# A change to a kernel

A Trainium2 kernel in Tile. Each change is traced through the code before it is run; then its result is given, and at the end why.

## The inputs

From the reference program:

~~~python
D_MODEL = 1024
BATCH = 1
SEQ = 512
DEPTH = 2
N_MIXERS = 2
SB_HEADS = 16
SB_HEAD_DIM = D_MODEL // SB_HEADS
Q_BLOCK = 128
D_RNN = (D_MODEL * 5) // 4
LRU_BLOCKS = 10
LRU_BLOCK_W = D_RNN // LRU_BLOCKS
CONV_W = 4
LRU_C = 8.0
D_FF = ((8 * D_MODEL // 3 + 127) // 128) * 128
N_SUB = 3
MACARON_W = 0.5
EPS = 1e-6
N_SB_LAYERS = (DEPTH + 1) // 2
N_LRU_LAYERS = DEPTH // 2
HEAD_DIM = 64
ROPE_THETA = 10000.0
RMS_EPS = 1e-6
N_BRANCH = 3
A_HEADS = 6
A_WIDTH = A_HEADS * HEAD_DIM
A_BLOCK = 256
A_TOPK = 3
A_QCHUNK = 32
B_HEADS = 6
B_WIDTH = B_HEADS * HEAD_DIM
B_KV_DIM = HEAD_DIM
B_TOPK = 256
B_IDX_HEADS = 4
B_IDX_DIM = HEAD_DIM
B_QCHUNK = 128
C_GROUPS = ((128, 1), (512, 4), (2048, 16))
C_SLOTS = 4
C_HEADS = C_SLOTS * len(C_GROUPS)
C_WIDTH = C_SLOTS * HEAD_DIM
C_BLOCK = 128
IN_WIDTH = sum(IN_SPLITS)
IN_OFFSETS = tuple(int(o) for o in np.cumsum(IN_SPLITS)[:-1])
_drawn_inputs = setup_inputs
def setup_inputs(seed=0):
    out = dict(first_inputs(seed))
    for name, value in second_inputs(seed + 1).items():
        if name != "x":
            out[name + "_2"] = value
    return out
def setup_inputs(seed=0):
    import zlib
    import numpy as np
    out = dict(_drawn_inputs(seed))
    spreads = {}
    factors = {'lru_b_r': 5.628, 'norm_g_2': 5.272, 'final_norm_g_2': 2.808}
    for name, (base, spread) in spreads.items():
        noise = np.random.default_rng([zlib.crc32(name.encode()), seed]).standard_normal(out[name].shape)
        drawn = base * np.exp(spread * noise) if base else spread * noise
        out[name] = jnp.asarray(drawn.astype(out[name].dtype))
    for name, factor in factors.items():
        out[name] = (out[name] * factor).astype(out[name].dtype)
    return out
~~~

## The kernel

This version passes the check below. Parts that the changes do not touch are left out, as marked.

~~~python
import contextlib
import heapq
import numpy as np
import concourse.bass as bass
from concourse import mybir
import concourse._compat as _compat
def _warn_once_fixed(msg, *args, **kwargs):
    pass
_compat.warn_once_per_call_stack = _warn_once_fixed
_compat.log.warn_once_per_call_stack = _warn_once_fixed
try:
    bass.log.warn_once_per_call_stack = _warn_once_fixed
except Exception:
    pass
F32 = mybir.dt.float32
F32R = mybir.dt.float32r
I32 = mybir.dt.int32
AF = mybir.ActivationFunctionType
OP = mybir.AluOpType
S = 512
D = 1024
KD = 8
DFF = 2816
KF = 22
DR = 1280
KR = 10
HD = 64
NEG = -1.0e30
FILL = -3.0e38
PICK = -3.3e38
O_AQ, O_AK, O_AV, O_AG = 0, 384, 768, 1152
O_BQ, O_BK, O_BV, O_BG = 1536, 1920, 1984, 2048
O_IQ, O_IK, O_IW = 2432, 2688, 2752
O_CQ, O_CK, O_CV, O_CG, O_MG = 2756, 3524, 4292, 5060, 5316
ROPE = np.concatenate([np.r_[16 * q:16 * q + 16, 32 + 16 * q:48 + 16 * q] for q in range(2)])
def span(a, n=128):
    return np.arange(a, a + n)
def ropecols(*starts):
    return np.concatenate([s + ROPE for s in starts])
def _each(br, *names):
    return [f"{n}{br}{m}" for m in range(KD) for n in names]
HYBRID_ORDER = (
    "idx vab aqk0 aqk1 ag0 aqk2 ag1 ag2 cv0 cqk00 cqk01 cg0 cg1 cv1 mg00 br00 mg01 br01 cqk10 mg02 br02 mg03 br03 "
    "cqk11 mg04 br04 bq0 mg05 br05 cqk20 mg06 br06 bq1 cqk21 mg07 br07 bq2 bg0 bg1 bg2").split()
HYBRID_ORDER += _each(2, "mg") + _each(2, "br") + _each(1, "mg") + _each(1, "br") + [f"out{m}" for m in range(KD)]
PAIRS = "A0 A1 A2 C00 C01 C10 C11 B0 C20 C21 B1 B2".split()
def segments():
    segs = []
    def ffn(l, i, mods):
        gu = [("ffn_w_gu", (l, i), span(128 * f + (DFF if u else 0))) for f in range(KF) for u in (0, 1)]
        jobs = [("gu0", gu[:3], KD)]
        jobs += [(f"gu{j}", [gu[j]], KD) for j in range(3, 2 * KF)]
        jobs += [(f"dn{m}", [("ffn_w_down", (l, i), span(128 * m))], KF) for m in range(KD)]
        segs.append((f"ffn{l}{i}", jobs, mods))
    def mod(l, s, j, a, b):
        return ((l, s, j), a, b)
    ffn(0, 0, [mod(0, 0, 2, 0.0, 0.15), mod(0, 1, 1, 0.15, 0.3), mod(0, 1, 0, 0.3, 0.45), mod(0, 1, 2, 0.45, 0.6),
               mod(0, 2, 1, 0.68, 0.78), mod(0, 2, 0, 0.78, 0.88), mod(0, 2, 2, 0.88, 0.98)])
    def q(p):
        return ("sb_w_qkv", (0,), span(128 * p))
    def k(p):
        return ("sb_w_qkv", (0,), span(D + 128 * p))
    jobs = []
    jobs.append(("v0", [("sb_w_qkv", (0,), span(2 * D, 512))], KD))
    for p in range(8):
        jobs.append((f"qk{p}", [q(p), k(p)], KD))
        if p == 2:
            jobs.append(("v1", [("sb_w_qkv", (0,), span(2 * D + 512, 512))], KD))
    for part in range(2):
        jobs += [(f"wo{part}{m}", [("sb_w_o", (0,), span(128 * m))], range(4 * part, 4 * part + 4)) for m in range(KD)]
    segs.append(("sb", jobs, []))
    ffn(0, 1, [mod(1, 0, 1, 0.05, 0.35), mod(1, 0, 0, 0.35, 0.65), mod(1, 0, 2, 0.65, 0.95)])
    ffn(1, 0, [mod(1, 1, 1, 0.02, 0.2), mod(1, 1, 0, 0.2, 0.4), mod(1, 1, 2, 0.4, 0.6),
               mod(1, 2, 1, 0.68, 0.78), mod(1, 2, 0, 0.78, 0.88), mod(1, 2, 2, 0.88, 0.98)])
    def xb(n):
        return ("lru_w_in", (0,), span(DR + 128 * n))
    jobs = [("xb0", [xb(n) for n in range(4)], KD)]
    order = ["xb4", "ri0", "ri1", "xb5", "ri2", "xb6", "ri3", "ri4", "xb7", "ri5", "xb8", "ri6", "ri7", "xb9", "ri8",
             "ga0", "ri9", "ga1"] + [f"ga{n}" for n in range(2, KR)]
    for o in order:
        n = int(o[2:])
        if o[:2] == "xb":
            jobs.append((o, [xb(n)], KD))
        elif o[:2] == "ga":
            jobs.append((o, [("lru_w_in", (0,), span(128 * n))], KD))
        else:
            jobs.append((o, [("lru_w_r", (0, n), span(0)), ("lru_w_i", (0, n), span(0))], 1))
    wo = [("lru_w_out", (0,), span(128 * m)) for m in range(KD)]
    jobs.append(("wo0", wo[:4], KR))
    jobs += [(f"wo{m}", [wo[m]], KR) for m in range(4, KD)]
    segs.append(("lru", jobs, []))
    ffn(1, 1, [])
    for l in range(2):
        def w(cols):
            return ("w_in_2", (l,), cols)
        jobs = []
        ab = np.concatenate([span(O_AV, 384), span(O_BV, 64), span(O_IW, 4), np.full(60, -1)])
        jobs.append(("idx", [w(ropecols(O_BK, O_IK)), w(ropecols(O_IQ, O_IQ + 64)), w(ropecols(O_IQ + 128, O_IQ + 192))], KD))
        jobs.append(("vab", [w(ab)], KD))
        todo = {}
        for p in range(3):
            todo[f"aqk{p}"] = [w(ropecols(O_AQ + 128 * p, O_AQ + 128 * p + 64)), w(ropecols(O_AK + 128 * p, O_AK + 128 * p + 64))], KD
            todo[f"bq{p}"] = [w(ropecols(O_BQ + 128 * p, O_BQ + 128 * p + 64))], KD
            todo[f"ag{p}"] = [w(span(O_AG + 128 * p))], KD
            todo[f"bg{p}"] = [w(span(O_BG + 128 * p))], KD
            for q in range(2):
                o = 256 * p + 128 * q
                todo[f"cqk{p}{q}"] = [w(ropecols(O_CQ + o, O_CQ + o + 64)), w(ropecols(O_CK + o, O_CK + o + 64))], KD
        for q in range(2):
            todo[f"cv{q}"] = [w(span(O_CV + 256 * q, 256 + 256 * q))], KD
            todo[f"cg{q}"] = [w(span(O_CG + 128 * q))], KD
        for br, (name, kt) in enumerate((("w_br_a_2", 3), ("w_br_b_2", 3), ("w_br_c_2", 2))):
            for m in range(KD):
                todo[f"mg{br}{m}"] = [w(span(O_MG + D * br + 128 * m))], KD
                todo[f"br{br}{m}"] = [(name, (l,), span(128 * m))], kt
        for m in range(KD):
            todo[f"out{m}"] = [("w_out_2", (l,), span(128 * m))], KD
        jobs = jobs[:2] + [(n,) + todo[n] for n in HYBRID_ORDER[2:]]
        segs.append((f"hy{l}", jobs, []))
    return segs
def rows_of(job):
    return range(job[2]) if isinstance(job[2], int) else job[2]
def layout(segs):
    slots, chunk_span = [], []
    for name, jobs, mods in segs:
        a = len(slots)
        for job in jobs:
            for kt in rows_of(job):
                for arr, ix, cols in job[1]:
                    n = len(cols) // 128
                    assert len(slots) % n == 0, (name, job[0])
                    for j in range(n):
                        slots.append((arr, ix, kt, cols[128 * j:128 * j + 128]))
        chunk_span.append((a / 8, len(slots) / 8))
    while len(slots) % 8:
        slots.append(None)
    entries = [("mod", (0, 0, 1), kt) for kt in range(KD)] + [("mod", (0, 0, 0), kt) for kt in range(KD)]
    at = {}
    for (name, jobs, mods), (a, b) in zip(segs, chunk_span):
        for vec, f0, f1 in mods:
            for kt in range(KD):
                c = int(a + (b - a) * (f0 + (f1 - f0) * (kt + 0.5) / KD))
                at.setdefault(c, []).append(("mod", vec, kt))
    for c in range(len(slots) // 8):
        entries.append(("w", slots[8 * c:8 * c + 8]))
        entries += at.get(c, [])
    return entries
def pack(entries, arrays, n=None):
    entries = entries[:n]
    out = np.zeros((len(entries), 128, 1024), np.float32)
    for i, e in enumerate(entries):
        if e[0] == "mod":
            (l, s, j), kt = e[1], e[2]
            c0 = (s * 3 + j) * D
            out[i] = arrays["mod_w"][l, 128 * kt:128 * kt + 128, c0:c0 + D]
            continue
        for j, t in enumerate(e[1]):
            if t is None:
                continue
# ... lines 160 to 164 left out
            keep = cols >= 0
            n_ = int(keep.sum())
            if n_ and (cols[:n_] == cols[0] + np.arange(n_)).all():
                out[i, :, 128 * j:128 * j + n_] = m[:, cols[0]:cols[0] + n_]
# ... lines 169 to 171 left out
VECS = {}
# ... lines 173 to 177 left out
NVEC = _n
def pack_vecs(a):
    cols = [a["c"].reshape(-1), a["mod_b"].reshape(-1), a["norm_g"].reshape(-1), a["final_norm_g"].reshape(-1),
            a["norm_g_2"].reshape(-1), a["final_norm_g_2"].reshape(-1), a["lru_conv_w"].reshape(-1),
            a["lru_conv_b"].reshape(-1), a["lru_b_r"].reshape(-1), a["lru_b_i"].reshape(-1), a["lru_lambda"].reshape(-1)]
    return np.ascontiguousarray(np.concatenate(cols).reshape(NVEC, 128).T)
# ... lines 184 to 200 left out
    for s in range(4):
        sel[s, (s // 2) * 128 + (s % 2) * 64:(s // 2) * 128 + (s % 2) * 64 + 64] = 1.0
    return {
        "k_ident": ident,
        "k_rope": np.concatenate([rc, rs], 1),
        "k_mask": np.concatenate([zero, causal, prev, causal, sub, sel], 1),
        "k_stick": np.concatenate([zero, stick], 1),
    }
CONST_SHAPES = {"k_ident": (128, 128), "k_rope": (128, 1024), "k_mask": (128, 1152), "k_stick": (128, 512)}
class Gen:
    def __init__(self, it):
        self.it = it
        self.done = False
class Kern:
    NSLOT = 76
    RAW = 4
    PAIRS_IN = 3
    FILL = 6, 6
    PACE = {"A": 7.0, "B": 8.0, "C0": 7.0, "C1": 7.0, "C2": 7.0}
    AHEAD = 4
    BANKS = {"mm": 4, "z": 2, "T": 1, "o": 1}
    def __init__(self, tc, io, upto=None):
        self.tc, self.nc, self.io = tc, tc.nc, io
        self.upto = upto
        self.vt = 0.0
        self.heap = []
        self.seq = 0
        self.uid = 0
        self.live = dict.fromkeys(self.BANKS, 0)
        self.lines = {t: [] for t in self.BANKS}
    def spawn(self, it, delay=0.0):
        g = Gen(it)
        if delay <= 0:
            self.step(g)
        else:
            self.seq += 1
            heapq.heappush(self.heap, (self.vt + delay, self.seq, g))
        return g
    def step(self, g):
        try:
            d = next(g.it)
        except StopIteration:
            g.done = True
            return
        self.seq += 1
        heapq.heappush(self.heap, (self.vt + d, self.seq, g))
    def pump(self):
        while self.heap and self.heap[0][0] <= self.vt:
            _, _, g = heapq.heappop(self.heap)
            self.step(g)
    def drain(self, cond=lambda: False):
        while self.heap and not cond():
            self.vt = max(self.vt, self.heap[0][0])
            _, _, g = heapq.heappop(self.heap)
            self.step(g)
    def need(self, cond):
        self.pump()
        if not cond():
            self.drain(cond)
        assert cond()
    def name(self, base):
        self.uid += 1
        return f"{base}_{self.uid}"
    def t(self, base="t", cols=512, dt=F32):
        return self.arena.tile([128, cols], dt, name=self.name(base), tag="t", bufs=self.NSLOT)
    def wide(self):
        return self.arena.tile([128, 1664], F32R, name=self.name("wide"), tag="wide", bufs=4)
    def tiny(self, base="s", cols=16, dt=F32):
        return self.small.tile([128, cols], dt, name=self.name(base), tag="s", bufs=40)
    def bank(self, tag):
        self.need(lambda: self.live[tag] < self.BANKS[tag])
        self.live[tag] += 1
        return self.psum.tile([128, 512], F32, name=self.name(tag), tag=tag, bufs=self.BANKS[tag])
    def get(self, tag):
        me = object()
        line = self.lines[tag]
        line.append(me)
        while line[0] is not me or self.live[tag] >= self.BANKS[tag]:
            yield 0.2
        line.pop(0)
        return self.bank(tag)
    def rel(self, tag, n=1):
        self.live[tag] -= n
    def mm(self, out, lhsT, rhs, start, stop, cost=None):
        if cost is None:
            n = 1
            for x in rhs.shape[1:]:
                n *= x
            cost = max(0.119, n * 0.00042)
            if lhsT.dtype == F32:
                cost = max(0.23, n * 0.00168)
        self.nc.tensor.matmul(out, lhsT, rhs, start=start, stop=stop, skip_group_check=True)
        self.vt += cost
    def transpose(self, out, in_):
        self.nc.tensor.transpose(out, in_, self.ident[:in_.shape[0], :in_.shape[0]])
        self.vt += 0.119
    def split(self, src, base="h", engine=None):
        h = self.t(base + "H", dt=F32R)
        self.nc.scalar.copy(h, src)
        l = self.t(base + "L", dt=F32R)
        (engine or self.nc.vector).tensor_tensor(l, src, h.bitcast(F32), OP.subtract)
        return h, l
    def stream_init(self, entries):
        self.entries = entries
        self.e_dma = 0
        self.e_conv = 0
        self.raws = {}
        self.parts = {}
        self.slot = 0
        self.w_conv = 0
        self.acc = {}
        self.full = set()
        self.pool_low = 0.0
        self.pool_credit = 0.0
    def stream_dma(self):
        while self.e_dma < len(self.entries) and self.e_dma < self.e_conv + self.RAW:
            raw = self.wpool.tile([128, 1024], F32, name=self.name("raw"), tag="raw", bufs=self.RAW)
            self.nc.sync.dma_start(raw, self.io["ws"][self.e_dma])
            self.raws[self.e_dma] = raw
            self.e_dma += 1
    def stream_step(self):
# ... lines 322 to 325 left out
        if e[0] == "mod":
# ... lines 327 to 329 left out
            c = self.cact[:, kt:kt + 1]
            for j, a in enumerate(self.acc[vec]):
                w = raw[:, 512 * j:512 * j + 512]
                if kt == 0:
# ... lines 334 to 338 left out
        else:
            for j in range(2):
                w = raw[:, 512 * j:512 * j + 512]
                h = self.wpool.tile([128, 512], F32R, name=self.name("wh"), tag="wh", bufs=self.AHEAD + 1)
                l = self.wpool.tile([128, 512], F32R, name=self.name("wl"), tag="wl", bufs=self.AHEAD + 1)
                self.nc.scalar.copy(h, w)
                self.pool_credit += self.pool_low
                eng = nc.vector
                if self.pool_credit >= 1.0:
# ... lines 348 to 354 left out
    def ahead(self, c):
        while self.w_conv < c + 1 + self.AHEAD and self.e_conv < len(self.entries):
            self.stream_step()
    def take(self, n):
        c, o = divmod(self.slot, 4)
        self.ahead(c)
        self.parts.pop(c - 1, None)
        self.slot += n
        h, l = self.parts[c]
        return h[:, 128 * o:128 * (o + n)], l[:, 128 * o:128 * (o + n)]
    def job(self, name):
        j = self.jobs.pop(0)
        assert j[0] == name, (j[0], name)
        return j
    def proj(self, name, mov, tag="mm"):
        job = self.job(name)
        n = len(job[1])
        rows = list(rows_of(job))
        ps = [self.bank(tag) for _ in range(n)]
        for i, kt in enumerate(rows):
            xh, xl = mov(kt)
            for j in range(n):
                wh, wl = self.take(1)
                self.mm(ps[j], wh, xh, i == 0, False)
                self.mm(ps[j], wh, xl, False, False)
                self.mm(ps[j], wl, xh, False, i == len(rows) - 1)
                self.pump()
        return ps
    def proj_tok(self, name, stat, banks):
        job = self.job(name)
        n = len(job[1][0][2])
        for kt in range(KD):
            wh, wl = self.take(n // 128)
            for b in range(4):
                out, first = banks[b]
                sh, sl = stat(kt, b)
                self.mm(out, sh, wh, first and kt == 0, False)
                self.mm(out, sh, wl, False, False)
                self.mm(out, sl, wh, False, kt == KD - 1)
                self.pump()
    def mod_mm(self, vec, ps, col):
        a = self.acc.pop(vec)
        for m in range(KD):
            self.mm(ps[:, col + m:col + m + 1], a[m // 4][:, 128 * (m % 4):128 * (m % 4) + 128], self.ones[:, 0:1], col + m == 0, True)
            yield
    def mod_end(self, vec, ps, m=0):
        l, s, j = vec
        nc = self.nc
        if vec not in self.mods:
            self.mods[vec] = self.modp.tile([128, 8], F32, name=self.name("mod"), tag="mod", bufs=10)
        n = ps.shape[1]
        out = self.mods[vec][:, m:m + n]
        nc.vector.tensor_tensor(out, ps, self.vec("mod_b", 8 * (9 * l + 3 * s + j) + m, n), OP.add)
        if j == 1:
            nc.vector.scalar_tensor_tensor(out, out, 1.0, self.vec("norm_g", 8 * (3 * l + s) + m, n), OP.add, OP.mult)
        elif j == 2:
            nc.vector.tensor_scalar(out, out, 1.0, 1.0 if s == 1 else 0.5, OP.add, OP.mult)
    def mod_vec(self, vec):
        ps = self.bank("T")
        a = self.acc.pop(vec)
        for m in range(KD):
            self.mm(ps[:, m:m + 1], a[m // 4][:, 128 * (m % 4):128 * (m % 4) + 128], self.ones[:, 0:1], m == 0, True)
        self.mod_end(vec, ps[:, 0:8])
        self.rel("T")
    def vec(self, name, a=0, n=None):
        o, w = VECS[name]
        return self.vecs[:, o + a:o + a + (w - a if n is None else n)]
    def square(self, m):
        nc = self.nc
        for key in range(2 if self.twice else 1):
            q = self.t("sq" if m == 0 else "sqt")
            if key:
                nc.scalar.activation(q, self.x[m], AF.Square, scale=self.vec("final_norm_g", m, 1))
            elif m == KD - 1 or self.quick:
                nc.scalar.activation(q, self.x[m], AF.Square)
            else:
                nc.gpsimd.tensor_tensor(q, self.x[m], self.x[m], OP.mult)
            if m == 0:
                self.sq[key] = q
            elif m == KD - 1:
                self.sq[key, "last"] = q
            else:
                nc.gpsimd.tensor_tensor(self.sq[key], self.sq[key], q, OP.add)
    def colsum(self, ps, col, tile, first):
        for b in range(4):
            self.mm(ps[:, col + b:col + b + 1], tile[:, 128 * b:128 * b + 128], self.ones[:, 0:1], first and b == 0, True)
    def rsqrt(self, v):
        nc = self.nc
        i = self.tiny("ri", 4, I32)
        nc.vector.tensor_scalar(i, v.bitcast(I32), 1, None, OP.logical_shift_right)
        y = self.tiny("ry", 4)
        nc.vector.tensor_scalar(y.bitcast(I32), i, -1.0, float(0x5F3759DF), OP.mult, OP.add)
        t = self.tiny("rt", 4)
        for _ in range(3):
            nc.vector.tensor_tensor(t, y, y, OP.mult)
            nc.vector.scalar_tensor_tensor(t, t, -0.5, v, OP.mult, OP.mult)
            nc.vector.scalar_tensor_tensor(y, t, 1.5, y, OP.add, OP.mult)
        return y
    def spread(self, y, tag):
        d = self.t("diag")
        for b in range(4):
            self.nc.vector.tensor_scalar(d[:, 128 * b:128 * b + 128], self.ident, y[:, b:b + 1], None, OP.mult)
        ps = self.bank(tag)
        return d, ps
    def spread_mm(self, d, ps):
        for b in range(4):
            self.mm(ps[:, 128 * b:128 * b + 128], self.ones, d[:, 128 * b:128 * b + 128], b == 0, True)
    def mean_eps(self, st):
        v = self.tiny("v", 4)
        self.nc.vector.tensor_scalar(v, st, 1.0 / D, 1e-6, OP.mult, OP.add)
        return v
# ... lines 466 to 471 left out
        for _ in range(self.FILL[0]):
# ... lines 473 to 479 left out
        for _ in range(self.FILL[1]):
# ... lines 481 to 494 left out
        def fill():
            yield from self.mod_mm(scale, ps, 0)
            yield from self.mod_mm(shift, ps, 8)
# ... lines 498 to 510 left out
    def last_norm(self):
        nc = self.nc
        st, (y,) = self.stats()
        self.rel("z")
        d, bc = self.spread(y, "o")
        self.spread_mm(d, bc)
        g = self.vec("final_norm_g_2")
        for m in range(KD):
            o = self.t("out")
            nc.vector.scalar_tensor_tensor(o, self.x[m], g[:, m:m + 1], bc, OP.mult, OP.mult)
            nc.sync.dma_start(self.io["out"][m], o)
        self.rel("o")
# ... lines 523 to 538 left out
    def whole(self, m):
        nc = self.nc
        self.square(m)
        if self.gain is not None:
# ... lines 543 to 549 left out
            d = self.dram.tile([128, 512], F32, name=self.name("xd"), tag="xd", bufs=2 * KD)
            nc.sync.dma_start(d, self.x[m])
            self.xd.append(d)
    def hmov(self, kt):
        return self.h[kt]
    def ffn(self, l, i):
        nc = self.nc
        s = 2 * i
        act = {}
        wide = [self.wide() for _ in range(4)]
        low = [wide[f // 3][:, 512 * (f % 3):512 * (f % 3) + 512] for f in range(12)]
        def evac(f, g, u):
            sg = self.t("sg")
            nc.scalar.activation(sg, g, AF.Silu)
            yield 0.7
            a = self.t("a")
            nc.vector.tensor_tensor(a, sg, u, OP.mult)
            self.rel("mm", 2)
            yield 0.8
            h = self.t("aH", dt=F32R)
            nc.scalar.copy(h, a)
            yield 0.8
            lo = low[f] if f < 12 else self.t("aL", dt=F32R)
            nc.vector.tensor_tensor(lo, a, h.bitcast(F32), OP.subtract)
            act[f] = (h, lo)
        g, u, nxt = self.proj("gu0", self.hmov)
        self.spawn(evac(0, g, u))
        j = 3
        while j < 2 * KF:
            g = nxt
            u, = self.proj(f"gu{j}", self.hmov)
            self.spawn(evac(j // 2, g, u))
            j += 1
            if j < 2 * KF:
                nxt, = self.proj(f"gu{j}", self.hmov)
                j += 1
        self.h = None
        def mov(kt):
            self.need(lambda: kt in act)
            return act[kt]
        gate = self.mod_of((l, s, 2))
        for m in range(KD):
            ps, = self.proj(f"dn{m}", mov)
            nc.vector.scalar_tensor_tensor(self.x[m], ps, gate[:, m:m + 1], self.x[m], OP.mult, OP.add)
            self.rel("mm")
            self.whole(m)
    def mod_of(self, vec):
        if vec not in self.mods:
            self.mod_vec(vec)
        return self.mods[vec]
    def stack_q(self, h, l):
        out = []
        for e in range(2):
            t = self.t("qs", dt=F32R)
            self.nc.sync.dma_start(t[0:64, :].bitcast(F32), h[64 * e:64 * e + 64, :].bitcast(F32))
            self.nc.sync.dma_start(t[64:128, :].bitcast(F32), h[64 * e:64 * e + 64, :].bitcast(F32))
            out.append(t)
        lo = self.t("ql", dt=F32R)
        self.nc.sync.dma_start(lo[0:64, :].bitcast(F32), l[64:128, :].bitcast(F32))
        return list(zip(out, (l, lo)))
    def stack_k(self, h, l):
        out = []
        for e in range(2):
            t = self.t("ks", dt=F32R)
            self.nc.sync.dma_start(t[0:64, :].bitcast(F32), h[64 * e:64 * e + 64, :].bitcast(F32))
            self.nc.sync.dma_start(t[64:128, :].bitcast(F32), l[64 * e:64 * e + 64, :].bitcast(F32))
            out.append(t)
        return out
    def score(self, z, q, k, qs, ks, first):
        self.mm(z, q[0][:, qs], k[:, ks], first, False)
        self.mm(z, q[1][0:64, qs], k[0:64, ks], False, True)
    def join(self, out, ps, e, view=lambda ap: (ap, ap)):
        nc = self.nc
        tmp = self.t("jt")
        a, b = 64 * e, 64 - 64 * e
        nc.scalar.copy(tmp[a:a + 64, :], ps[b:b + 64, :])
        yield 0.8
        nc.vector.tensor_tensor(out(a), tmp[a:a + 64, :], ps[a:a + 64, :], OP.add)
        self.rel("o")
        yield 0.8
    def evac_t(self, ps, moves):
        nc = self.nc
        def dst(t, o, n, step):
            if n == 1 or step == 1:
                return t[:, 128 * o:128 * (o + n)]
            v = t[:, 128 * o:128 * (o + step * (n - 1) + 1)]
            ap = [list(q) for q in v.ap]
            return bass.AP(tensor=v.tensor, offset=v.offset, ap=[ap[0], [128 * step, n], [1, 128]])
        def src(c, n, step):
            v = ps[:, c:c + 128 * n]
            return v if n == 1 or step == 1 else v.rearrange("p (n k) -> p n k", n=n)
# ... lines 641 to 646 left out
    def pack_pair(self, e, o):
        return [[(e, 0), (e, 2)], [(e, 3)], [(e, 1), (o, 1)], [(o, 0), (o, 2)], [(o, 3)]]
    def causal_evac(self, ps, pack):
        moves = []
        c = 0
        for head, b in pack:
            if head not in self.pt:
                self.pt[head] = [self.wide(), self.wide()]
                self.left[head] = 4
            moves.append((c, b + 1, self.pt[head], b, 3))
            c += 128 * (b + 1)
        return self.evac_t(ps, moves)
    def causal_pv(self, head, v):
        ps = yield from self.get("o")
        pt = self.pt.pop(head)
        for kt in range(4):
            for part in range(2):
                self.mm(ps[:, 128 * kt:512], v(kt), pt[part][:, 512 * kt:512 * kt + 512 - 128 * kt], kt == 0 and part == 0, True)
        return ps
    def stick(self):
        nc = self.nc
        mask = self.t("stick")
        nc.sync.dma_start(mask, self.io["k_stick"])
        V = {}
        def v_evac(group, ps):
            for b in range(4):
                for j in range(2):
                    V[2 * group + j, b] = vt = self.t("v", dt=F32R)
                    v4 = vt.rearrange("p (h a d) -> p h a d", h=4, a=2)
                    src = ps[b][:, 256 * j:256 * j + 256].rearrange("p (h d) -> p h d", h=4)
                    nc.scalar.copy(v4[:, :, 0, :], src)
                    yield 0.4
                    nc.vector.tensor_tensor(v4[:, :, 1, :], src, v4[:, :, 0, :].bitcast(F32), OP.subtract)
                    yield 0.4
                self.rel("mm")
        def stat(kt, b):
            return self.h[kt][0][:, 128 * b:128 * b + 128], self.h[kt][1][:, 128 * b:128 * b + 128]
        heads, O, outs = {}, {}, {}
        self.pt, self.left = {}, {}
        queue = []
        def qk_evac(p, qp, kp):
            qh = self.t("qH", dt=F32R)
            nc.scalar.copy(qh, qp)
            yield 0.7
            ql = self.t("qL", dt=F32R)
            nc.vector.tensor_tensor(ql, qp, qh.bitcast(F32), OP.subtract)
            self.rel("mm")
            kh = self.t("kH", dt=F32R)
            nc.scalar.copy(kh, kp)
            yield 0.8
            kl = self.t("kL", dt=F32R)
            nc.vector.tensor_tensor(kl, kp, kh.bitcast(F32), OP.subtract)
            self.rel("mm")
            qs = self.stack_q(qh, ql)
            yield 0.8
            ks = self.stack_k(kh, kl)
            yield 6.0
            for e in range(2):
                heads[2 * p + e] = (qs[e], ks[e])
            for pk in self.pack_pair(2 * p, 2 * p + 1):
                queue.append(pk)
        def unit(pk):
            z = yield from self.get("z")
            c = 0
            segs = []
            for head, b in pk:
                w = 128 * (b + 1)
                self.score(z[:, c:c + w], *heads[head], slice(128 * b, 128 * b + 128), slice(0, w), c == 0)
                segs.append((head, b, c, w))
                c += w
            keep = self.t("keep")
            nc.scalar.activation(keep, z, AF.Sigmoid, scale=-0.125)
            beta = self.t("beta")
            nc.scalar.activation(beta, z, AF.Sigmoid, scale=0.125)
            self.rel("z")
            yield 1.5
            R = self.t("R")
            for head, b, c, w in segs:
                dg = beta[:, c + w - 128:c + w]
                nc.gpsimd.affine_select(dg, dg, [[-1, 128]], OP.is_gt, 0.0, base=0, channel_multiplier=1)
                nc.vector.tensor_tensor_scan(R[:, c:c + w][:, ::-1], keep[:, c:c + w][:, ::-1],
                                             mask[:, 512 - w:512][:, ::-1], 1.0, op0=OP.mult, op1=OP.max)
            yield 1.5
            for head, b, c, w in segs:
                nc.vector.tensor_tensor(beta[:, c:c + w - 1], beta[:, c:c + w - 1], R[:, c + 1:c + w], OP.mult)
            yield 0.9
            T = yield from self.get("T")
            for i in range(4):
                self.transpose(T[:, 128 * i:128 * i + 128], beta[:, 128 * i:128 * i + 128])
            yield from self.causal_evac(T, pk)
            yield 1.0
            for head, b, c, w in segs:
                self.left[head] -= 1
                if self.left[head] == 0:
                    self.spawn(pv(head))
        def pv(head):
            e = head % 2
            ps = yield from self.causal_pv(head, lambda kt: V[head // 4, kt][:, 128 * (head % 4):128 * (head % 4) + 128])
            if e == 0:
                outs[head // 2] = self.t("osum")
            out = outs[head // 2]
            yield 0.1
            yield from self.join(lambda a: out[a:a + 64, :], ps, e)
            if e == 1:
                O[head // 2] = out
        def driver():
            while len(O) < 8:
                if queue:
                    self.spawn(unit(queue.pop(0)))
                    yield 3.1
                else:
                    yield 0.5
        banks = [self.bank("mm") for _ in range(4)]
        self.proj_tok("v0", stat, [(b, True) for b in banks])
        self.spawn(v_evac(0, banks))
        self.spawn(driver())
        for p in range(8):
            qp, kp = self.proj(f"qk{p}", self.hmov)
            self.spawn(qk_evac(p, qp, kp))
            if p == 2:
                banks = [self.bank("mm") for _ in range(4)]
                self.proj_tok("v1", stat, [(b, True) for b in banks])
                self.spawn(v_evac(1, banks))
        self.h = None
        gate = self.mod_of((0, 1, 2))
        parts = {}
        def mov(kt):
            self.need(lambda: kt in O)
            if kt not in parts:
                parts[kt] = self.split(O[kt], "o")
            return parts[kt]
        self.quick = True
        for part in range(2):
            for m in range(KD):
                ps, = self.proj(f"wo{part}{m}", mov)
                nc.vector.scalar_tensor_tensor(self.x[m], ps, gate[:, m:m + 1], self.x[m], OP.mult, OP.add)
                self.rel("mm")
                if part:
                    self.square(m)
        self.quick = False
        self.drain()
    def lru_consts(self):
        nc = self.nc
        lam = self.vec("lam")
        t = [self.const.tile([128, KR], F32, name=f"lru{i}") for i in range(6)]
        nc.scalar.activation(t[0], lam, AF.Abs)
        nc.scalar.activation(t[0], t[0], AF.Exp, scale=-1.0)
        nc.scalar.activation(t[0], t[0], AF.Ln, bias=1.0)
        nc.vector.tensor_scalar(t[1], lam, -1.0, 0.0, OP.mult, OP.max)
        nc.vector.tensor_tensor(t[1], t[1], t[0], OP.add)
        nc.vector.tensor_scalar(t[2], t[1], 0.5 * 8.0, None, OP.mult)
        nc.vector.tensor_scalar(t[3], t[2], -1.0, None, OP.mult)
        nc.vector.tensor_scalar(t[4], self.vec("b_r"), 0.5, None, OP.mult)
        nc.vector.tensor_scalar(t[5], self.vec("b_i"), 0.5, None, OP.mult)
        self.sp4, self.nsp4, self.hbr, self.hbi = t[2:]
    def lru(self):
        nc = self.nc
        xc, xs, a_, om, ix, y = {}, {}, {}, {}, {}, {}
        gates = {}
# ... lines 806 to 840 left out
        def beta(n):
            nc.scalar.activation(om[n], om[n], AF.Sqrt)
            yield 1.0
            nc.vector.scalar_tensor_tensor(ix[n], ix[n], 0.5, om[n], OP.mult, OP.mult)
            nc.vector.tensor_tensor_scan(om[n], a_.pop(n), ix[n], 0.0, op0=OP.mult, op1=OP.add)
# ... lines 846 to 859 left out
        def second():
            self.need(lambda: len(om) == KR)
            bs = [self.spawn(beta(n)) for n in range(KR)]
            self.need(lambda: all(b.done for b in bs))
        for n, ps in enumerate(self.proj("xb0", self.hmov)):
            self.spawn(conv(n, ps))
        late = []
        for name in [j[0] for j in self.jobs]:
            n = int(name[2:])
            if name[:2] == "xb":
                ps, = self.proj(name, self.hmov)
                self.spawn(conv(n, ps))
            elif name[:2] == "ri":
                self.need(lambda: n in xs)
                r, i = self.proj(name, lambda kt: xs[n], "z")
                xs.pop(n)
                self.spawn(gate_ri(n, r, i))
            elif name[:2] == "ga":
                ps, = self.proj(name, self.hmov)
                if n < 2:
                    late.append((n, ps))
                    if n == 1:
                        second()
                        for q in late:
                            self.spawn(out(*q))
                else:
                    self.spawn(out(n, ps))
            else:
                if name == "wo0":
                    self.h = None
                gate = self.mod_of((1, 1, 2))
                def mov(kt):
                    self.need(lambda: kt in y)
                    return y[kt]
                for j, ps in enumerate(self.proj(name, mov)):
                    m = n + j
                    nc.vector.scalar_tensor_tensor(self.x[m], ps, gate[:, m:m + 1], self.x[m], OP.mult, OP.add)
                    self.rel("mm")
                    self.square(m)
    def hybrid_consts(self):
        nc = self.nc
        self.causal, m, self.sel = (self.t("hc", w) for w in (512, 384, 256))
        nc.sync.dma_start(self.causal, self.io["k_mask"][:, 0:512])
        nc.sync.dma_start(m, self.io["k_mask"][:, 512:896])
        nc.sync.dma_start(self.sel, self.io["k_mask"][:, 896:1152])
        self.band, self.sub = m[:, 0:256], m[:, 256:384]
# ... lines 906 to 923 left out
    DILATED = (lambda t: t.rearrange("p (i r) -> p r i", r=4), lambda t: t.rearrange("p (r i) -> p r i", r=4))
    VIEWS = (None, DILATED, DILATED)
    def softmax(self, pk, key, mask, store=None, normal=True):
        nc = self.nc
        z = (yield from self.get("z"))
        T = self.t("T")
        n = len(pk)
        mx, sm = self.tiny("mx"), self.tiny("sm")
        segs = []
        c = 0
        for i, (head, b, ks) in enumerate(pk):
            w = ks.stop - ks.start
            q, k = key(head)
            self.score(z[:, c:c + w], q, k, slice(128 * b, 128 * b + 128), ks, i == 0)
            at = (mx[:, i:i + 1], sm[:, i:i + 1]) if store is None else store(head, b)
            segs.append((c, w, at))
            nc.vector.tensor_tensor_reduce(T[:, c:c + w], z[:, c:c + w], mask(head, b, w), 1.0, -3.0e38, OP.add, OP.max,
                                           accum_out=at[0])
            c += w
# ... lines 943 to 946 left out
        else:
            for i, (_, _, at) in enumerate(segs):
                nc.vector.tensor_scalar(nm[:, i:i + 1], at[0], -0.125, None, OP.mult)
        yield 1.3
        for i, (c, w, at) in enumerate(segs):
            nc.scalar.activation(T[:, c:c + w], T[:, c:c + w], AF.Exp, scale=0.125, bias=nm[:, i:i + 1], accum_out=at[1])
        yield 1.3
# ... lines 954 to 963 left out
    def hybrid(self, l):
# ... lines 965 to 970 left out
        self.pool_low = 0.5
# ... lines 972 to 976 left out
        iq, ik, iw, V, amask = {}, {}, {}, {}, {}
# ... lines 978 to 982 left out
        sl4 = stat_l.rearrange("p (b c) -> p b c", b=4)
        def stat(kt, b):
            return self.h[kt][0][:, 128 * b:128 * b + 128], self.h[kt][1][:, 128 * b:128 * b + 128]
        def stat_dilated(kt, b):
            return tuple(t.rearrange("p (i r) -> p r i", r=4)[:, b, :] for t in self.h[kt])
        def factors():
# ... lines 989 to 1005 left out
            yd = self.dram.tile([4, 128], F32, name=self.name("yd"), tag="yd", bufs=2)
            y2 = self.iwp.tile([128, 12], F32, name=self.name("y2"), tag="y2", bufs=2)
# ... lines 1008 to 1012 left out
        def idx_evac(ps):
            kh, kl = yield from self.rope(ps[0])
            bk, ikk = self.stack_k(kh, kl)
            k_["B"] = bk
            ik[0] = ikk
            for j in (1, 2):
                h, lo = yield from self.rope(ps[j])
                a, b = self.stack_q(h, lo)
                iq[2 * j - 2], iq[2 * j - 1] = a, b
            yield 5.0
            iq["ready"] = True
        def v_evac(ps, tags, heads, key):
            for b in range(4):
                y = inv["dilated" if key == "C1" else "token"][:, b:b + 1]
                tiles = []
                for j in range(0, heads, 4):
                    n = min(4, heads - j)
                    vt = self.t("v", 128 * n, F32R)
                    v4 = vt.rearrange("p (h a d) -> p h a d", h=n, a=2)
                    src = ps[b][:, 64 * j:64 * (j + n)].rearrange("p (h d) -> p h d", h=n)
                    nc.scalar.activation(v4[:, :, 0, :], src, AF.Identity, scale=y)
                    yield 0.4
                    nc.vector.scalar_tensor_tensor(v4[:, :, 1, :], src, y, v4[:, :, 0, :].bitcast(F32), OP.mult, OP.subtract)
                    tiles.append(vt)
                    yield 0.4
                if key == "AB":
                    iw[b] = self.iwp.tile([128, 4], F32, name=self.name("iw"), tag="iw", bufs=8)
                    nc.scalar.activation(iw[b], ps[b][:, 448:452], AF.Identity, scale=inv["sixteenth"][:, b:b + 1])
                V[key, b] = tiles
                if tags[b]:
                    self.rel(tags[b])
        def pair_evac(kind, j, qp, kp, view=None):
            qh, ql = yield from self.rope(qp, view)
            if kp is not None:
                kh, kl = yield from self.rope(kp, view)
            while waiting[0] != f"{kind}{j}":
                yield 1.0
            qs = self.stack_q(qh, ql)
# ... lines 1051 to 1098 left out
        def keyed(hd):
            return q_[hd], k_[hd]
        def causal_mask(hd, b, w):
            if hd[0] == "B" and b:
                return amask[b][:, 0:w]
            return self.causal[:, 512 - w:512]
        def causal_unit(pk):
            ps = yield from self.softmax([(hd, b, slice(0, 128 * (b + 1))) for hd, b in pk], keyed, causal_mask)
            yield from self.causal_evac(ps, pk)
            yield 1.0
            for hd, b in pk:
                self.left[hd] -= 1
                if self.left[hd] == 0:
                    self.spawn(causal_out(hd))
# ... lines 1113 to 1127 left out
        def c_mask(hd, b, w):
            if hd[0] == "C2":
                return self.sub
            if w == 256:
                return self.band
            return self.causal[:, 384:512]
        def c_store(hd, b):
            c = 32 * int(hd[0][1]) + hd[1]
            return sm4[:, b, c:c + 1], sl4[:, b, c:c + 1]
        def c_keys(hd, b):
            if hd[0] == "C0" and b:
                return slice(128 * b - 128, 128 * b + 128)
            return slice(128 * b, 128 * b + 128)
# ... lines 1141 to 1190 left out
        def mixture():
# ... lines 1192 to 1206 left out
            R = slice(0, 4)
# ... lines 1208 to 1238 left out
        def gate_evac(kind, j, ps):
            g = self.t("g")
            nc.vector.tensor_tensor(g, ps, inv["row"], OP.mult)
            self.rel("mm")
            yield 0.8
            th = self.t("th")
            nc.scalar.activation(th, g, AF.Tanh, scale=0.5)
            yield 0.8
            nc.vector.scalar_tensor_tensor(th, th, 1.0, g, OP.add, OP.mult)
            gsil[kind, j] = th
            yield from arrive(kind, j)
        def arrive(kind, j):
            if (kind, j) in gsil and (kind, j) in outs:
                o, g = outs.pop((kind, j)), gsil.pop((kind, j))
                nc.vector.scalar_tensor_tensor(o, o, 0.5, g, OP.mult, OP.mult)
                yield 0.8
                h = self.t("yH", dt=F32R)
                nc.scalar.copy(h, o)
                yield 0.8
                lo = self.t("yL", dt=F32R)
                nc.vector.tensor_tensor(lo, o, h.bitcast(F32), OP.subtract)
                Y[kind, j] = (h, lo)
        def ready(kind):
            if kind == "B" and len(amask) < 3:
                return False
            return ("AB" if kind in "AB" else "C0" if kind == "C0" else "C1", 3) in V
        def driver():
            while True:
                if queue and ready(queue[0][1][0][0][0]):
                    f, pk = queue.pop(0)
                    self.spawn(f(pk))
                    yield self.PACE[pk[0][0][0]]
                else:
                    if not waiting and not queue:
                        return
                    yield 0.5
# ... lines 1275 to 1278 left out
        banks = [self.bank(t) for t in tags]
# ... lines 1280 to 1286 left out
        def finished():
            return sum(done.values())
        def reload():
            self.xd = xd
            self.load_x()
            if "x" in inv:
                g = self.vec("final_norm_g")
                for m in range(KD):
                    nc.vector.scalar_tensor_tensor(self.x[m], self.x[m], g[:, m:m + 1], inv["x"], OP.mult, OP.mult)
            if l == 0:
                self.gain, self.hname = self.vec("norm_g_2", 8, 8), "g"
        def mg_evac(br, m, ps):
            th = self.t("sig")
            nc.vector.tensor_tensor(th, ps, inv["row"], OP.mult)
            self.rel("mm")
            yield 0.8
            nc.scalar.activation(th, th, AF.Tanh, scale=0.5)
            sig[br, m] = th
# ... lines 1305 to 1323 left out
        BR = (("A", 3), ("B", 3), ("C", 2))
# ... lines 1325 to 1358 left out
        def mov(kt):
            self.need(lambda: type(merged[kt]) is tuple)
            return merged[kt]
# ... lines 1362 to 1367 left out
    def load_x(self):
        self.x = []
        for m in range(KD):
            x = self.t("x")
            self.nc.sync.dma_start(x, self.xd[m])
            self.x.append(x)
        self.xd = []
    def run(self):
        tc, nc = self.tc, self.nc
        with contextlib.ExitStack() as es:
            ent = es.enter_context
            self.const = ent(tc.tile_pool(name="const", bufs=1))
            self.modp = ent(tc.tile_pool(name="modp", bufs=1))
            self.small = ent(tc.tile_pool(name="small", bufs=1))
            self.iwp = ent(tc.tile_pool(name="iwp", bufs=1))
            self.wpool = ent(tc.tile_pool(name="wpool", bufs=1))
            self.arena = ent(tc.tile_pool(name="arena", bufs=1))
            self.psum = ent(tc.tile_pool(name="psum", bufs=1, space=bass.MemoryType.PSUM))
            self.dram = ent(tc.tile_pool(name="dram", bufs=1, space=bass.MemoryType.DRAM))
            self.body()
    def body(self):
# ... lines 1389 to 1397 left out
        self.vecs = self.const.tile([128, NVEC], F32, name="vecs")
        nc.sync.dma_start(self.vecs, self.io["vecs"])
        self.ident = self.const.tile([128, 128], F32, name="ident")
        nc.sync.dma_start(self.ident, self.io["k_ident"])
        self.ones = self.const.tile([128, 128], F32, name="ones")
        nc.gpsimd.memset(self.ones, 1.0)
        self.cact = self.const.tile([128, 8], F32, name="cact")
# ... lines 1405 to 1414 left out
        def shown(name):
            if self.upto == name:
                for m in range(KD):
                    nc.sync.dma_start(self.io["out"][m], self.x[m])
                return True
        for l in range(2):
            for i in range(2):
                self.norm(l, 2 * i)
                self.jobs = self.segs[f"ffn{l}{i}"]
                if (l, i) == (1, 1):
                    self.twice = True
                    self.gain = self.modp.tile([128, 8], F32, name="gain")
# ... lines 1427 to 1448 left out
def kernel(**inputs):
# ... lines 1450 to 1460 left out
    io = {n: nc.dram_tensor(n, v.shape, mybir.dt.from_np(v.dtype), kind="ExternalInput").ap() for n, v in arrays.items()}
    io["out"] = nc.dram_tensor("out", (KD, 128, S), F32, kind="ExternalOutput").ap()
# ... lines 1463 to 1468 left out
~~~

## The check

Each version is built for the chip and then run in the instruction-level simulator with its race detector on. The run must end, and the outputs must be finite and agree with the reference within bounds. A version can fail by a data race, a semaphore race, a deadlock, NaN or inf, wrong values, a read of memory that it has not written, or a refusal by the build. The simulator fills memory that was never written with NaN and refuses most reads of bytes that still belong to an earlier tile. Tile gives a tile its slot at its first write; tiles of one tag take their slots in the order in which the code first writes them, while other ready work may be reordered; a deadlock over slots is found when the kernel is built. The race detector takes semaphore waits and drains, with what follows from them, as order. Queue order serves between TensorE's matmuls and transposes, except in the row-tile case below; on another engine it does not order a compute instruction's write after an earlier compute instruction's read, whatever the distance. It also counts as data races, when nothing orders them, two engines on one PSUM bank and 32-partition quadrant, reads included; two matmuls from different row tiles of one tiling mode into one bank and quadrant; and two Pool instructions in which different Q7 cores both read or both write the same 16 partitions, the cores being counted from each operand's start partition. A wait on an engine's compute instruction covers its earlier compute instructions. Most reads of SBUF or PSUM bytes last written under another tensor's name are refused, padding included.

## Change 1, to the kernel above

~~~diff
--- before.py
+++ after.py
@@ -44,6 +44,8 @@
     "cqk11 mg04 br04 bq0 mg05 br05 cqk20 mg06 br06 bq1 cqk21 mg07 br07 bq2 bg0 bg1 bg2").split()
 HYBRID_ORDER += _each(2, "mg") + _each(2, "br") + _each(1, "mg") + _each(1, "br") + [f"out{m}" for m in range(KD)]
 PAIRS = "A0 A1 A2 C00 C01 C10 C11 B0 C20 C21 B1 B2".split()
+STICK_ORDER = "qk0 qk1 v0 qk2 qk3 v1 qk4 qk5 qk6 qk7".split()
+STICK_PARTS = range(0, 5), range(5, 7), range(7, 8)
 def segments():
     segs = []
     def ffn(l, i, mods):
@@ -61,13 +63,14 @@
     def k(p):
         return ("sb_w_qkv", (0,), span(D + 128 * p))
     jobs = []
-    jobs.append(("v0", [("sb_w_qkv", (0,), span(2 * D, 512))], KD))
-    for p in range(8):
-        jobs.append((f"qk{p}", [q(p), k(p)], KD))
-        if p == 2:
-            jobs.append(("v1", [("sb_w_qkv", (0,), span(2 * D + 512, 512))], KD))
-    for part in range(2):
-        jobs += [(f"wo{part}{m}", [("sb_w_o", (0,), span(128 * m))], range(4 * part, 4 * part + 4)) for m in range(KD)]
+    for o in STICK_ORDER:
+        n = int(o[-1])
+        if o[0] == "v":
+            jobs.append((o, [("sb_w_qkv", (0,), span(2 * D + 512 * n, 512))], KD))
+        else:
+            jobs.append((o, [q(n), k(n)], KD))
+    for part, pairs in enumerate(STICK_PARTS):
+        jobs += [(f"wo{part}{m}", [("sb_w_o", (0,), span(128 * m))], pairs) for m in range(KD)]
     segs.append(("sb", jobs, []))
     ffn(0, 1, [mod(1, 0, 1, 0.05, 0.35), mod(1, 0, 0, 0.35, 0.65), mod(1, 0, 2, 0.65, 0.95)])
     ffn(1, 0, [mod(1, 1, 1, 0.02, 0.2), mod(1, 1, 0, 0.2, 0.4), mod(1, 1, 2, 0.4, 0.6),
@@ -216,7 +219,7 @@
     RAW = 4
     PAIRS_IN = 3
     FILL = 6, 6
-    PACE = {"A": 7.0, "B": 8.0, "C0": 7.0, "C1": 7.0, "C2": 7.0}
+    PACE = {"S": 4.2, "A": 7.0, "B": 8.0, "C0": 7.0, "C1": 7.0, "C2": 7.0}
     AHEAD = 4
     BANKS = {"mm": 4, "z": 2, "T": 1, "o": 1}
     def __init__(self, tc, io, upto=None):
@@ -671,12 +674,13 @@
         def v_evac(group, ps):
             for b in range(4):
                 for j in range(2):
-                    V[2 * group + j, b] = vt = self.t("v", dt=F32R)
+                    vt = self.t("v", dt=F32R)
                     v4 = vt.rearrange("p (h a d) -> p h a d", h=4, a=2)
                     src = ps[b][:, 256 * j:256 * j + 256].rearrange("p (h d) -> p h d", h=4)
                     nc.scalar.copy(v4[:, :, 0, :], src)
                     yield 0.4
                     nc.vector.tensor_tensor(v4[:, :, 1, :], src, v4[:, :, 0, :].bitcast(F32), OP.subtract)
+                    V[2 * group + j, b] = vt
                     yield 0.4
                 self.rel("mm")
         def stat(kt, b):
@@ -741,6 +745,8 @@
                     self.spawn(pv(head))
         def pv(head):
             e = head % 2
+            while (head // 4, 3) not in V:
+                yield 0.5
             ps = yield from self.causal_pv(head, lambda kt: V[head // 4, kt][:, 128 * (head % 4):128 * (head % 4) + 128])
             if e == 0:
                 outs[head // 2] = self.t("osum")
@@ -753,20 +759,20 @@
             while len(O) < 8:
                 if queue:
                     self.spawn(unit(queue.pop(0)))
-                    yield 3.1
+                    yield self.PACE["S"]
                 else:
                     yield 0.5
-        banks = [self.bank("mm") for _ in range(4)]
-        self.proj_tok("v0", stat, [(b, True) for b in banks])
-        self.spawn(v_evac(0, banks))
         self.spawn(driver())
-        for p in range(8):
-            qp, kp = self.proj(f"qk{p}", self.hmov)
-            self.spawn(qk_evac(p, qp, kp))
-            if p == 2:
+        self.pool_low = 0.5
+        for name in STICK_ORDER:
+            n = int(name[-1])
+            if name[0] == "v":
                 banks = [self.bank("mm") for _ in range(4)]
-                self.proj_tok("v1", stat, [(b, True) for b in banks])
-                self.spawn(v_evac(1, banks))
+                self.proj_tok(name, stat, [(b, True) for b in banks])
+                self.spawn(v_evac(n, banks))
+            else:
+                qp, kp = self.proj(name, self.hmov)
+                self.spawn(qk_evac(n, qp, kp))
         self.h = None
         gate = self.mod_of((0, 1, 2))
         parts = {}
@@ -776,14 +782,15 @@
                 parts[kt] = self.split(O[kt], "o")
             return parts[kt]
         self.quick = True
-        for part in range(2):
+        for part in range(len(STICK_PARTS)):
             for m in range(KD):
                 ps, = self.proj(f"wo{part}{m}", mov)
                 nc.vector.scalar_tensor_tensor(self.x[m], ps, gate[:, m:m + 1], self.x[m], OP.mult, OP.add)
                 self.rel("mm")
-                if part:
+                if part == len(STICK_PARTS) - 1:
                     self.square(m)
         self.quick = False
+        self.pool_low = 0.0
         self.drain()
     def lru_consts(self):
         nc = self.nc
~~~

### Trace

1. Hunks in order.
 - `STICK_ORDER` and `STICK_PARTS` are new module names.
 - `segments` emits sb jobs in that order, with output rows 0-4, 5-6 and 7.
 - `PACE` gains "S": 4.2.
 - `v_evac` stores V after its second half is written.
 - `pv` polls until `(head // 4, 3)` is in V.
 - The driver yields 4.2 and is spawned before any projection. `pool_low` is 0.5 in `stick`. v0 follows qk1, and v1 follows qk3.
 - The output loop has three parts, with `square` in the last, and `pool_low` returns to 0.0.
 - Tags touched: t, wide, raw, wh, wl, and banks mm, z, T, o.

2. Weight stream. `layout` asserts `len(slots) % n == 0`. Each qk job is 8*2 = 16 slots and v0 has n = 4. With v0 after qk0 and qk1, it starts 32 slots into the segment, and v1 starts at 32+32+32 = 96. Both are multiples of 4, as before. `take(4)` needs `self.slot % 4 == 0`, and 32 and 96 keep that. Output jobs take 8*5 + 8*2 + 8*1 = 64 slots, the same as 2*8*4. The following segments keep their offsets.

3. Names. `job` asserts `j[0] == name`. The job list and the consumer walk the same `STICK_ORDER`, then `wo{part}{m}` for parts 0 to 2. `rows_of` returns the range itself. For part 2 the row list has one entry: the first matmul has start true and the third has stop true. Each product still runs as hh, hl, lh. That closes.

4. Numerics of three parts. Each part performs `x[m] += gate*ps`. The rows 0-4, 5-6 and 7 cover 0..7 once, and `square(m)` runs once per m, after the last addition. `parts` caches the splits, so each O is split once.

5. mm banks. qk0 takes two and qk1 takes two. v0 then asks for four, and `bank` drains until `qk_evac` of pair 1 has released both, 1.5 after its spawn. The evacuation generators need no mm bank, so `need` ends. After v0, qk2 needs two banks, and `v_evac` releases one per b. Middle trip qk4 after v1 is the same. The last is qk7, followed by wo00 with one bank. No cycle.

6. V completeness. `v_evac` runs b = 0..3, with j = 0 then 1. The key `(2*group+j, 3)` is set after the same j of b = 0, 1, 2. Heads 0-7 use V[0] and V[1], and heads 8-15 use V[2] and V[3]. Moving the store after the subtraction means that pv's matmuls are traced after both writes of vt, so Tile records the read after the write. Under the old position, a pv traced between them could have read an unwritten low half.

7. Question: can the wide tiles deadlock? `wide` has bufs=4 and each head holds two. Head 0 and head 1 hold all four. On the virtual clock, qk0 ends near 10.3 and heads 0 and 1 arrive near 20.6. Units start about every 4.8 to 5.3, so the sixth (head 2) starts near 45 and evacuates near 50. v0 runs from about 22.7 to 48 (96 matmuls of 0.215 plus unit work), and V[0,3] appears near 55. So the first writes of head 2's wides are traced before pv(0). That write must wait for PV(0) or PV(1).

8. Does PV(0) depend on the blocked write? It reads V, head 0's own wides and an o bank. V comes from mm banks and the weight stream, neither of which uses wide or T. The blocked evacuation holds T, so later transposes stop, but keep, beta and R need only z and t. No t tile traced before the v tiles depends on a wide 5 write. Other ready work may be reordered, so PV(0) can be scheduled. A cycle would need PV(2) to take o before PV(0) and PV(1), since tiles of one tag take their slots in the order in which the code first writes them. pv(2) is spawned only after unit 7 (start near 55) has finished its evacuation, while V[0,3] is near 55. pv(0) and pv(1) reach `get("o")` first.

9. Question: can pv(1) overtake pv(0)? Both poll every 0.5, and pv(1) reads `outs[head // 2]`, which only e == 0 creates. A pv(1) that gets o first would raise a KeyError while tracing. Pumps come every 0.645, so both are popped at each pump in a fixed relative order set when pv(1) is spawned. That depends on where unit 4's final `yield 1.0` falls against pv(0)'s poll, and on score or transpose costs between. The yields of `evac_t` are among the left-out lines, so the order cannot be settled. It remains a real risk, not a demonstrated fault.

10. Slots of tag t, a middle trip near v1: x 8, h 16, mask 1, V up to 16, two pairs at 6, O about 3, the accumulators in `self.acc` 8, and temporaries about 10. That is roughly 74 of 76. At qk7, V group 0 is gone and O has about 5. In the output phase h is dropped and parts holds at most 16. The exact count is not formable because `h_tiles` is left out, but nothing here exceeds 76.

11. `pool_low`. The low subtraction moves by halves to `eng` in `stream_step`, whose branch is partly left out. The operands raw, h and l are SBUF tiles, so the GPSIMD ban on PSUM is not met. `hybrid` uses the same value 0.5. Pool also runs `affine_select` on beta over 128 partitions from 0, the same core split as the low parts and on different tiles. Tile orders the raw, wh and wl slots. The DVE and Pool port lock described in the Trainium skill's SBUF page costs time only.

12. Drivers. `while len(O) < 8` ends once all heads have joined, and `mov` drains until `kt in O`. For kt = 7 the heap still holds the driver and units, and none of them wants mm. `mod_of((0, 1, 2))` takes T through `need`, which drains until unit T work releases it.

13. Weighing. No data race, unwritten read or illegal operand follows from the printed lines. The riskiest new access is pv's read of V, closed by the poll on `(head // 4, 3)` together with the moved store. What remains is the trace-time order of pv(0), pv(1) and pv(2): a wrong order would stop the build, either on the missing `outs` entry or in a slot cycle. The forecast is a pass, with that reservation.

Verdict before the run: it passes the check (chance of passing: 62 in 100).

### Result

The version passed the check.

## Why change 1 passed

A near version read memory that it had not written, or went out of bounds:

~~~text
RuntimeError: Attempt to read data for sbuf tensor v_781_3715 (id: 714) accessed memory that's potentially conflicting with
  - kL_684_3297 (line 268, 
~~~

From that version to this one:

~~~diff
--- before.py
+++ after.py
@@ -675,5 +675,5 @@
             for b in range(4):
                 for j in range(2):
-                    V[2 * group + j, b] = vt = self.t("v", dt=F32R)
+                    vt = self.t("v", dt=F32R)
                     v4 = vt.rearrange("p (h a d) -> p h a d", h=4, a=2)
                     src = ps[b][:, 256 * j:256 * j + 256].rearrange("p (h d) -> p h d", h=4)
@@ -681,4 +681,5 @@
                     yield 0.4
                     nc.vector.tensor_tensor(v4[:, :, 1, :], src, v4[:, :, 0, :].bitcast(F32), OP.subtract)
+                    V[2 * group + j, b] = vt
                     yield 0.4
                 self.rel("mm")
~~~

The weak place is the handover of V. The change puts v0 after qk1, so units for heads 0 and 1 can finish while V is still missing, and `pv` must poll `(head // 4, 3) not in V`. That poll is only as good as the moment the key is set. Program order decides what Tile can track: a read traced before the write of its bytes has no such write to wait for.

In the near version `V[2 * group + j, b] = vt = self.t("v", dt=F32R)` set the key before the subtraction, with a `yield 0.4` between the copy and the write of `v4[:, :, 1, :]`. A waiting `pv` could wake in that gap and trace matmuls over a tile whose low halves were unwritten. The message fits: a read of a `v` tile meets bytes still belonging to `kL`, an earlier user of tag t. The message names these two tiles; the reading instruction is not printed.

Here `V[2 * group + j, b] = vt` follows the subtraction. Tiles b = 0..2 are stored earlier, so key 3 implies all four are fully written. The first kernel has the early store too, but there v0 was projected and `v_evac(0, banks)` spawned before qk0, and v1's evacuation began long before heads 8 and up were ready.

On a chip. No chip run of this version is shown, and a pass in the simulator leaves that open.

The trace in hindsight. The forecast was right. Step 6 decided it: it places the store after both writes and names the old position's "unwritten low half", which is the near version's failure. Recounted: v0 and v1 start at slots 32 and 96, the output parts take 40 + 16 + 8 = 64 slots, v0 has 96 matmuls. Units counted from 0, pv(1) follows unit 4 and pv(2) follows unit 7. Step 9's overtaking of pv(0) and step 8's wide cycle did not occur in this build. Step 10's tile count is an estimate resting on the left-out `h_tiles`; steps 9 and 11 rest partly on `evac_t` and `stream_step`.

To carry over. When a reordering makes a consumer poll a Python dictionary for a tile, check that the key is stored only after the last write to that tile is traced.
